# Two-layer hybrid trunk of convolution mixers, attention and gated convolutional FFN

A Trainium2 kernel in raw Bass, and a series of changes to it. Each change is traced through the code, then its result is given.

The kernel keeps 512 tokens of width 1024 in SBUF and runs two layers, each engine walking its own `Fori(0, DEPTH)` loop. The sync engine streams weight units into two `raw` buffers; ACT writes the high part and DVE the low part of each unit into four `wsp` slots, and the PE forms each product from three matmuls into PSUM. Seven normalisation events per layer pass from ACT squares in `sq` through Pool adds (none for the one square of `ckv`), a PE sum, a DVE variance, a Pool power, a DVE diagonal and a PE spread to an ACT copy. Hand-overs between engines are ordered by counting semaphores; inside the layer loop most thresholds are the layer index times a per-layer count plus an offset, with a further term in the inner loops. ACT also reloads the `rope` table twice per layer by DMA, and the sync engine stores the result at the end.

## The inputs

The reference program's inputs, by name, type and shape:

~~~text
x: float32 [1, 512, 1024]
norm_mix_pre: float32 [2, 1024]
norm_mix_post: float32 [2, 1024]
norm_ffn_pre: float32 [2, 1024]
norm_ffn_post: float32 [2, 1024]
w_in: float32 [2, 1024, 2592]
conv_a: float32 [2, 3, 256]
conv_b: float32 [2, 31, 256]
conv_b_bias: float32 [2, 256]
ln_b_gain: float32 [2, 256]
ln_b_bias: float32 [2, 256]
mla_q_norm: float32 [2, 384]
mla_kv_norm: float32 [2, 128]
w_uq: float32 [2, 384, 384]
w_ukv: float32 [2, 128, 512]
w_out: float32 [2, 1024, 1024]
w_ffn_up: float32 [2, 1024, 5632]
conv_ffn: float32 [2, 3, 5632]
w_ffn_down: float32 [2, 2816, 1024]
~~~

## The kernel

This version passes the check below. Parts that the changes do not touch are left out, as marked.

~~~python
import concourse.bass as bass
from concourse import mybir
from contextlib import ExitStack
P = 128
T = 512
TC = T // P
D = 1024
KD = D // P
DEPTH = 2
GW = 256
HEADS = 4
DH = 64
MLA_ROPE = 32
MLA_QK = DH + MLA_ROPE
Q_RANK, KV_RANK = 384, 128
D_FF = 2816
NF = D_FF // P
EPS = 1e-6
MASKED = -1e30
MOBA_SCALE = DH ** -0.5
MLA_SCALE = MLA_QK ** -0.5
CF_TAPS, SC_TAPS, FFN_TAPS = 31, 3, 3
# ... lines 23 to 27 left out
IN_COLS = KR0 + MLA_ROPE
SMALL = []
# ... lines 30 to 35 left out
NSMALL = _at
VC = {n: a for n, a, _ in SMALL}
VC["conv_ffn"] = NSMALL
NTAPROWS = FFN_TAPS * 2 * NF
HALFROWS = NTAPROWS // 2
NVEC = NSMALL + NTAPROWS
W_IN_COLS = ([CF0 + GW, CF0, CF0 + GW + P, CF0 + P]
# ... lines 43 to 47 left out
U_VAL = 8
U_KR = 11
U_UQ, U_UKV = 21, 23
U_OUT = 24
U_UP = U_OUT + KD
U_DOWN = U_UP + 2 * NF
DOWN_PARTS = ((0, 8), (8, 8), (16, 6))
NU = U_DOWN + 3 * KD
RAW, SPLIT = 2, 4
LEAD = 3
G_CF, G_QK, G_V, G_CKV, G_KR, G_CQ, G_SC = 0, 4, 8, 10, 11, 12, 15
G_MQ, G_MK, G_MV, G_PV = 21, 25, 29, 31
G_OUT = 39
G_UP = G_OUT + KD
G_DOWN = G_UP + 2 * NF
NG = G_DOWN + KD
STAT, SCORE0, PT_BANKS = 4, 5, (3, 7)
def bank_of(g):
    if G_MQ <= g < G_OUT:
        return (g - G_MQ) % 3
    return {0: g, 1: g - G_OUT, 2: g - G_UP, 3: g - G_DOWN}[(g >= G_OUT) + (g >= G_UP) + (g >= G_DOWN)] % 4
EVENTS = ["pre_mix", "ln", "ckv", "cq", "post_mix", "pre_ffn", "post_ffn"]
SQUARES = dict(pre_mix=KD, ln=2, ckv=1, cq=3, post_mix=KD, pre_ffn=KD, post_ffn=KD)
WIDTH = dict(pre_mix=D, ln=GW, ckv=KV_RANK, cq=Q_RANK, post_mix=D, pre_ffn=D, post_ffn=D)
NEV = len(EVENTS)
NSQ = sum(SQUARES.values())
NADD = sum(n - 1 for n in SQUARES.values())
def squares_before(ev):
    return sum(SQUARES[e] for e in EVENTS[:EVENTS.index(ev)])
def adds_before(ev):
    return sum(SQUARES[e] - 1 for e in EVENTS[:EVENTS.index(ev)])
N_EVAC = G_OUT + 2 * NF
N_YEVAC = 2 * KD
N_XH = 2 * KD
CF_SHARE = {3: 1, 4: 1, 5: 1, 6: 1, 7: 1, 8: 5, 9: 4, 10: 4, 11: 3, 12: 4, 13: 6}
assert sum(CF_SHARE.values()) == CF_TAPS
N_ATT = 2 * HEADS * TC
V_STEPS = 2 + 1 + (CF_TAPS - 1) + (4 + 1 + 2 + HEADS) + 2 * (1 + SC_TAPS) + 2 + N_ATT + 2 * KD + NF * (2 * FFN_TAPS)
ATT_TAIL = 4
def hybrid_trunk_kernel(nc, inp, rope_tables, out):
    f32 = mybir.dt.float32
    f32r = mybir.dt.float32r
    ALU = mybir.AluOpType
    ACT = mybir.ActivationFunctionType
    def fp(ap):
        return ap.bitcast(f32)
    with ExitStack() as ctx:
        sem_names = {}
        def sem(name):
            sem_names[name] = ctx.enter_context(nc.semaphore(name))
            return sem_names[name]
        base = -(-nc.sbuf_base // 32) * 32
        at = [base]
        def place(name, shape, dt, offset=None):
            size = 4
            for n in shape[1:]:
                size *= n
            if offset is None:
                offset = at[0]
                at[0] += -(-size // 32) * 32
            return nc.alloc_sbuf_tensor_at(name, shape, dt, offset=offset)
# ... lines 109 to 113 left out
        SLOT = 2 * T * 4
# ... lines 115 to 148 left out
        Y_SLOT = dict(a=0, b=2, c=4, d=6)
        QM, KM, VM, VL, CQN, CKVN, PT = 8, 10, 12, 14, 16, 19, 16
        def slot(n):
            return slots_at + n * SLOT
# ... lines 153 to 167 left out
        ps = ctx.enter_context(nc.psum_tensor("ps", [P, 8, T], f32))
# ... lines 169 to 193 left out
        spread_done = sem("spread_done")
        scale_done = sem("scale_done")
        cf_tanh = sem("cf_tanh")
        cf_u_set = sem("cf_u_set")
        cf_prod = sem("cf_prod")
        cf_sum = sem("cf_sum")
        cf_conv = sem("cf_conv")
        mean_done = sem("mean_done")
# ... lines 202 to 224 left out
        exp_done = sem("exp_done")
        prob_done = sem("prob_done")
        pt_done = sem("pt_done")
        pt_hi = sem("pt_hi")
        pt_ready = sem("pt_ready")
        pv_hi = sem("pv_hi")
        c_gate = sem("c_gate")
        tanh_done = sem("tanh_done")
        f_done = sem("f_done")
        f_hi = sem("f_hi")
        f_ready = sem("f_ready")
        ot_done = sem("ot_done")
        out_set = sem("out_set")
        stored = sem("stored")
        def weight_source(u, l, i=0):
            if u < U_UQ:
                if u in (U_VAL, U_VAL + 1):
                    r0 = (u - U_VAL) * 4 * P
                    v = inp["w_in"][l, r0:r0 + 4 * P, MB0 + 2 * GW:MB0 + 3 * GW]
                    return v.rearrange("(k p) n -> p k n", p=P), 4, 2 * P
                n = P if u != U_KR else MLA_QK
                if W_IN_COLS[u] == 0:
                    l = (l + DEPTH) % DEPTH
                v = inp["w_in"][l, :, W_IN_COLS[u]:W_IN_COLS[u] + n]
                return v.rearrange("(k p) n -> p k n", p=P), KD, n
            if u < U_UKV:
                c0 = (u - U_UQ) * 2 * MLA_QK
                v = inp["w_uq"][l, :, c0:c0 + 2 * MLA_QK]
                return v.rearrange("(k p) n -> p k n", p=P), 3, 2 * MLA_QK
            if u == U_UKV:
                return inp["w_ukv"][l, :, :].rearrange("(k p) n -> p k n", p=P), 1, 2 * GW
            if u < U_UP:
                m = u - U_OUT
                v = inp["w_out"][l, :, m * P:(m + 1) * P]
                return v.rearrange("(k p) n -> p k n", p=P), KD, P
            if u < U_DOWN:
                j = u - U_UP
                v = inp["w_ffn_up"][l, :, bass.ds((j % 2) * D_FF + (j // 2) * P + i * P, P)]
                return v.rearrange("(k p) n -> p k n", p=P), KD, P
            m, part = divmod(u - U_DOWN, 3)
            k0, nk = DOWN_PARTS[part]
            v = inp["w_ffn_down"][l, k0 * P:(k0 + nk) * P, bass.ds(m * P + i * P, P)]
            return v.rearrange("(k p) n -> p k n", p=P), nk, P
        def unit_elements(u):
            if u == U_KR:
                return KD * MLA_QK
            if U_UQ <= u < U_UKV:
                return 3 * 2 * MLA_QK
            return 2 * GW if u == U_UKV else KD * P
        def released(u):
            if u < U_UQ:
                return group_done, (u + 1 if u != U_VAL else u + 2), NG
            if u < U_OUT:
                return group_done, (G_MQ + 2, G_MQ + 4, G_PV)[u - U_UQ], NG
            if u < U_UP:
                return group_done, G_OUT + u - U_OUT + 1, NG
            if u < U_DOWN:
                return group_done, G_UP + u - U_UP + 1, NG
            m, part = divmod(u - U_DOWN, 3)
            return (group_done, G_DOWN + m + 1, NG) if part == 2 else (down_part, 2 * m + part + 1, 2 * KD)
        def weights(u):
            n = {True: 2 * P}.get(u in (U_VAL, U_VAL + 1), P)
            if u == U_KR:
                n = MLA_QK
            if U_UQ <= u < U_UKV:
                n = 2 * MLA_QK
            if u == U_UKV:
                n = 2 * GW
            nk = unit_elements(u) // n
            return wsp[:, u % SPLIT, :, 0:nk * n].rearrange("p s (k n) -> p s k n", n=n)
        def split_hi(act, u, l, i=0, per=0, first=False):
            n = unit_elements(u % NU)
            act.wait_ge(raw_in[u % RAW], l * (NU // RAW * 16) + i * (per // RAW * 16) + 16 * (u // RAW + 1))
            if not first and u >= SPLIT:
                s, count, step = released(u - SPLIT)
                act.wait_ge(s, l * step + i * (per if s is group_done else 2 * per // 3) + count)
            act.activation(wsp[:, u % SPLIT, 0, 0:n], raw[:, u % RAW, 0:n], ACT.Copy).then_inc(hi_done, 1)
        def split_lo(dve, u, l, i=0, per=0):
            n = unit_elements(u % NU)
            dve.wait_ge(hi_done, l * NU + i * per + u + 1)
            dve.tensor_tensor(wsp[:, u % SPLIT, 1, 0:n], raw[:, u % RAW, 0:n], fp(wsp[:, u % SPLIT, 0, 0:n]),
                              ALU.subtract).then_inc(lo_done, 1)
        def col(name, c=0):
            a = VC[name] + c
            return vec[:, a:a + 1]
        block = ctx.enter_context(nc.Block())
        @block.sync
        def _(sp):
            def load(u, l, i=0, per=0, wait=True):
                if wait:
                    sp.wait_ge(lo_done, l * NU + i * per + u - 1)
                src, nk, n = weight_source(u % NU, l if u < NU else (l + 1) % DEPTH, i)
                dst = raw[:, u % RAW, 0:nk * n].rearrange("p (k n) -> p k n", n=n)
                sp.dma_start(dst, src).then_inc(raw_in[u % RAW], 16)
            for c in range(TC):
                sp.dma_start(x_tok[:, c, :], inp["x"][0, c * P:(c + 1) * P, :]).then_inc(x_in[c], 16)
            load(0, 0, wait=False)
            load(1, 0, wait=False)
            load(2, 0)
            with sp.Fori(0, DEPTH) as l:
                for u in range(LEAD, U_UP):
                    load(u, l)
                with sp.Fori(0, NF // 2) as i:
                    for j in range(4):
                        u = U_UP + j
                        sp_u = l * NU + i * 4 + u - 1
                        src, nk, n = weight_source(u, l, i * 2)
                        dst = raw[:, u % RAW, 0:nk * n].rearrange("p (k n) -> p k n", n=n)
                        sp.wait_ge(raw_in[u % RAW], 16)
                        sp.wait_ge(lo_done, sp_u)
                        sp.dma_start(dst, src).then_inc(raw_in[u % RAW], 16)
                with sp.Fori(0, 2) as i:
                    for j in range(12):
                        u = U_DOWN + j
                        sp_u = l * NU + i * 12 + u - 1
                        src, nk, n = weight_source(u, l, i * 4)
                        dst = raw[:, u % RAW, 0:nk * n].rearrange("p (k n) -> p k n", n=n)
                        sp.wait_ge(raw_in[u % RAW], 16)
                        sp.wait_ge(lo_done, sp_u)
                        sp.dma_start(dst, src).then_inc(raw_in[u % RAW], 16)
                for u in range(NU, NU + LEAD):
                    load(u, l)
            out_v = out[0, :, :].rearrange("(c p) f -> p c f", p=P)
            for k in range(KD):
                sp.wait_ge(out_set, k + 1)
                sp.dma_start(out_v[:, :, k * P:(k + 1) * P], out_tok[:, :, k * P:(k + 1) * P]).then_inc(stored, 16)
            sp.wait_ge(rope_in, 16 * (2 * DEPTH + 1))
            sp.wait_ge(stored, 16 * KD)
        @block.tensor
        def _(pe):
            def product(dst, a, b, start, stop):
                pe.matmul(dst, a[0], b[0], start=start, stop=False, skip_group_check=True)
                pe.matmul(dst, a[0], b[1], start=False, stop=False, skip_group_check=True)
                return pe.matmul(dst, a[1], b[0], start=False, stop=stop, skip_group_check=True)
            def weights_ready(u, l, i=0, per=0):
                pe.wait_ge(lo_done, l * NU + i * per + u + 1)
            def dense(g, u, bank, rhs, l, m=P, c0=0):
                w = weights(u)
                nk = len(rhs)
                for k in range(nk):
                    last = product(ps[0:m, bank, :], (w[:, 0, k, c0:c0 + m], w[:, 1, k, c0:c0 + m]), rhs[k],
                                   k == 0, k == nk - 1)
                last.then_inc(group_done, 1)
            def pair(tile, rows_=slice(0, P)):
                return tile[rows_, 0, :], tile[rows_, 1, :]
            x_pairs = [(xn[:, k, 0, :], xn[:, k, 1, :]) for k in range(KD)]
            def bank_free(l, count):
                pe.wait_ge(evac, l * N_EVAC + count)
            def stat(ev, l):
                n, e = SQUARES[ev], EVENTS.index(ev)
                if n > 1:
                    pe.wait_ge(add_done, l * NADD + adds_before(ev) + n - 1)
                else:
                    pe.wait_ge(sq_done, l * NSQ + squares_before(ev) + n)
                if e:
                    pe.wait_ge(scale_done, l * NEV + e)
                for c in range(TC):
                    last = pe.matmul(ps[:, STAT, c:c + 1], sq[:, 0, c * P:(c + 1) * P], ones[:, 0:1],
                                     start=True, stop=True)
                last.then_inc(stat_done, 1)
            def spread(ev, l):
                pe.wait_ge(diag_done, l * NEV + EVENTS.index(ev) + 1)
                pe.matmul(ps[:, STAT, :], ones[:, :], diag[:, :, :].rearrange("p c t -> p (c t)"),
                          start=True, stop=True).then_inc(spread_done, 1)
            def together(units, groups, l, ready):
                for u in units:
                    weights_ready(u, l)
                for k in range(KD):
                    ready(k)
                    for u, g in zip(units, groups):
                        w = weights(u)
                        last = product(ps[:, bank_of(g), :], (w[:, 0, k, :], w[:, 1, k, :]), x_pairs[k],
                                       k == 0, k == KD - 1)
                        if k == KD - 1:
                            last.then_inc(group_done, 1)
            pe.wait_ge(ident_set, 6)
            for k in range(KD):
# ... lines 402 to 408 left out
            pe.wait_ge(rows_in, 16 * (len(SMALL) + 2))
            for l0 in range(DEPTH):
                for t, (n, c0) in enumerate(((NSMALL, 0), (HALFROWS, NSMALL), (HALFROWS, NSMALL + HALFROWS))):
                    last = pe.transpose(ps[:, 5 + l0, c0:c0 + n], rows[0:n, l0, t, :], ident[0:n, 0:n])
                last.then_inc(vt_done, 1)
            with pe.Fori(0, DEPTH) as l:
                together([0, 1, 2], [0, 1, 2], l, lambda k: pe.wait_ge(xl_done, l * N_XH + k + 1))
                weights_ready(3, l)
# ... lines 417 to 419 left out
                for g in range(4, G_MQ):
                    if g in (G_V, G_V + 1):
                        weights_ready(U_VAL + 1, l)
                        bank_free(l, g - 3)
                        for h in range(2):
                            c = 2 * (g - G_V) + h
                            for k in range(KD):
                                w = weights(U_VAL + k // 4)
                                xk = [xn[:, k, s, c * P:(c + 1) * P] for s in range(2)]
                                last = product(ps[:, bank_of(g), h * GW:(h + 1) * GW], xk,
                                               (w[:, 0, k % 4, :], w[:, 1, k % 4, :]), k == 0, k == KD - 1)
                        last.then_inc(group_done, 1)
                    else:
                        weights_ready(g, l)
                        bank_free(l, g - 3)
                        dense(g, g, bank_of(g), x_pairs, l, m=MLA_QK if g == G_KR else P)
                    if g == 13:
                        pe.wait_ge(cf_conv, l + 1)
                        pe.wait_ge(cf_sum, (l + 1) * (CF_TAPS - 1))
                        pe.wait_ge(scale_done, l * NEV + 1)
                        for c in range(2):
                            last = pe.matmul(ps[:, STAT, :], ones[:, :], cf_out[:, c, :], start=c == 0, stop=c == 1)
# ... lines 442 to 454 left out
                def projection_bank(g):
                    bank_free(l, g - 2 if g - G_MQ >= 3 else G_MQ)
# ... lines 457 to 469 left out
                for half in range(2):
                    g = G_MV + half
                    projection_bank(g)
                    for j in range(2):
                        c = 2 * half + j
                        last = product(ps[:, bank_of(g), j * GW:(j + 1) * GW],
                                       [hid[:, CKVN, s, c * P:(c + 1) * P] for s in range(2)],
                                       [wkv[:, s, :, DH:2 * DH] for s in range(2)], True, True)
                    last.then_inc(group_done, 1)
                def scores(t):
                    h, c = divmod(t, TC)
# ... lines 481 to 496 left out
                def transposes(t):
                    c = t % TC
                    pe.wait_ge(prob_done, l * N_ATT + t + 1)
                    if t >= 2:
                        pe.wait_ge(pt_ready, l * N_ATT + t - 1)
                    for kc in range(c + 1):
                        last = pe.transpose(ps[:, PT_BANKS[t % 2], kc * P:(kc + 1) * P],
                                            prob[:, t % 2, kc * P:(kc + 1) * P], ident[:, :])
                    last.then_inc(pt_done, 1)
                def values(h):
                    g = G_PV + h
                    pe.wait_ge(pt_ready, l * N_ATT + TC * h + TC)
                    projection_bank(g)
                    v = vm if h < HEADS else vl
                    c0 = (h % HEADS) // 2 * P
                    for kc in range(TC):
                        last = product(ps[:, bank_of(g), kc * P:T], [v[:, s, kc, c0:c0 + P] for s in range(2)],
                                       [pt[:, s, kc, kc * P:T] for s in range(2)], kc == 0, kc == TC - 1)
                    last.then_inc(group_done, 1)
                pe.wait_ge(qk_ready, l * 8 + 4)
                for t in range(N_ATT + ATT_TAIL):
# ... lines 518 to 544 left out
                with pe.Fori(0, 2) as i:
                    for j in range(12):
# ... lines 547 to 554 left out
                        for k in range(nk):
                            last = product(ps[:, m, :], (w[:, 0, k, :], w[:, 1, k, :]), pair(hid[:, k0 + k]),
                                           k0 + k == 0, k0 + k == NF - 1)
                        last.then_inc(group_done if part == 2 else down_part, 1)
                stat("post_ffn", l)
                spread("post_ffn", l)
            for k in range(KD):
                pe.wait_ge(x_done, KD + (DEPTH * 2 - 1) * KD + k + 1)
                if k >= 4:
                    pe.wait_ge(out_set, k - 3)
                for c in range(TC):
                    last = pe.transpose(ps[:, k % 4, c * P:(c + 1) * P], x[:, k, c * P:(c + 1) * P], ident[:, :])
                last.then_inc(ot_done, 1)
        @block.gpsimd
        def _(pool):
            pool.memset(ident[:, :], 0.0).then_inc(ident_set, 1)
            pool.memset(causal[:, :], 0.0).then_inc(ident_set, 1)
            pool.memset(ones[:, :], 1.0).then_inc(ident_set, 1)
            pool.wait_ge(ident_set, 3)
            pool.affine_select(out=ident[:, :], in_=ident[:, :], compare_op=ALU.not_equal, fill=1.0, base=0,
                               pattern=[[-1, P]], channel_multiplier=1).then_inc(ident_set, 1)
            pool.affine_select(out=causal[:, T - P:T], in_=causal[:, T - P:T], compare_op=ALU.is_ge, fill=MASKED,
                               base=0, pattern=[[-1, P]], channel_multiplier=1).then_inc(ident_set, 1)
            pool.memset(power[:, :], -0.5).then_inc(ident_set, 1)
            def sums(ev, l):
                for k in range(1, SQUARES[ev]):
                    pool.wait_ge(sq_done, l * NSQ + squares_before(ev) + k + 1)
                    if k > 1:
                        pool.wait_ge(add_done, l * NADD + adds_before(ev) + k - 1)
                    pool.tensor_tensor(sq[:, 0, :], sq[:, 0, :], sq[:, 1, :], ALU.add).then_inc(add_done, 1)
                pool.wait_ge(var_done, l * NEV + EVENTS.index(ev) + 1)
                pool.tensor_tensor(rstd[:, :], var[:, :], power[:, :], ALU.pow).then_inc(rstd_done, 1)
            pool.wait_ge(ident_set, 6)
            with pool.Fori(0, DEPTH) as l:
                sums("pre_mix", l)
                for j in range(1, CF_TAPS):
                    pool.wait_ge(cf_prod, l * CF_TAPS + j + 1)
                    if j > 1:
                        pool.wait_ge(cf_sum, l * (CF_TAPS - 1) + j - 1)
                    pool.tensor_tensor(cf_out[:, 1, :], cf_out[:, 1, :], cf_tmp[:, j % 2, :], ALU.add)\
                        .then_inc(cf_sum, 1)
                sums("ln", l)
                sums("ckv", l)
                sums("cq", l)
                sums("post_mix", l)
                sums("pre_ffn", l)
                sums("post_ffn", l)
        @block.vector
        def _(dve):
            class Steps:
                n, base = 0, 0
                def mark(self, ins):
                    ins.then_inc(v_step, 1)
                    self.n += 1
                def wait(self):
                    dve.wait_ge(v_step, self.base + self.n)
            st = Steps()
            for k in range(KD):
                dve.wait_ge(xt_done, k + 1)
                dve.tensor_copy(x[:, k, :], ps[:, k % 4, :]).then_inc(x_done, 1)
            for l0 in range(DEPTH):
                dve.wait_ge(vt_done, l0 + 1)
                dve.tensor_copy(vec_all[:, l0, :], ps[:, 5 + l0, 0:NVEC]).then_inc(vec_all_set, 1)
            for u in range(LEAD):
                split_lo(dve, u, 0)
            def event_var(ev, l):
                dve.wait_ge(stat_done, l * NEV + EVENTS.index(ev) + 1)
                dve.tensor_scalar(var[:, :], ps[:, STAT, 0:TC], 1.0 / WIDTH[ev], EPS, ALU.mult, ALU.add)\
                   .then_inc(var_done, 1)
            def event_diag(ev, l):
                dve.wait_ge(rstd_done, l * NEV + EVENTS.index(ev) + 1)
                dve.tensor_tensor(diag[:, :, :], ident[:, :].unsqueeze(1).to_broadcast([P, TC, P]),
                                  rstd[:, :].unsqueeze(2).to_broadcast([P, TC, P]), ALU.mult)\
                   .then_inc(diag_done, 1)
            def scale_ready(ev, l):
                dve.wait_ge(scale_done, l * NEV + EVENTS.index(ev) + 1)
            def group_ready(g, l):
                dve.wait_ge(group_done, l * NG + g + 1)
            def normed_lo(name, k, n, l):
                dve.wait_ge(xh_done, l * N_XH + n + 1)
                dve.scalar_tensor_tensor(xn[:, k, 1, :], x[:, k, :], col(name, k), fp(xn[:, k, 0, :]),
                                         ALU.mult, ALU.subtract).then_inc(xl_done, 1)
            def own(s, count):
                dve.wait_ge(s, count)
            with dve.Fori(0, DEPTH) as l:
                st.base, st.n = l * V_STEPS, 0
                dve.wait_ge(vec_all_set, 2)
                dve.tensor_copy(vec[:, :], vec_all[:, l, :]).then_inc(vec_set, 1)
                dve.memset(cf_u[:, :, 0:CF_TAPS - 1], 0.0)
                st.mark(dve.memset(sc_u[:, 0:SC_TAPS - 1], 0.0))
                own(vec_set, l + 1)
# ... lines 646 to 648 left out
                event_var("pre_mix", l)
                dve.wait_ge(rstd_done, l * NEV + 1)
                dve.tensor_copy(rstd_mix[:, :], rstd[:, :])
                event_diag("pre_mix", l)
                scale_ready("pre_mix", l)
                def ev_count(g):
                    return l * N_EVAC + g + 1
                def scaled(dst, g, rows_=slice(0, P)):
                    dve.tensor_tensor(dst, ps[rows_, bank_of(g), :], scale_main[rows_, :], ALU.mult)\
                       .then_inc(evac, 1)
                    own(evac, ev_count(g))
                def rotate(e, shuf, half, rows_, g):
                    mask = [(j + half) % (2 * half) if j < 2 * half else j for j in range(32)]
                    src = ps[rows_, bank_of(g), :]
                    dve.tensor_tensor(e, src, rope[rows_, 0, :], ALU.mult)
                    dve.stream_shuffle(shuf, src, mask).then_inc(evac, 1)
                    own(evac, ev_count(g))
                    st.mark(dve.tensor_tensor(shuf, shuf, rope[rows_, 1, :], ALU.mult))
                    st.wait()
                    return dve.tensor_tensor(e, e, shuf, ALU.add)
                def rot_lo(n):
                    dve.wait_ge(rot_hi, l * 8 + n + 1)
                    if n < 4:
                        dst, e = hid[:, (QM, KM, QM + 1, KM + 1)[n]], mb_rot[:, n % 2, :]
                    else:
                        dst, e = xn[0:MLA_QK, n - 4], ml_rot[0:MLA_QK, n % 2, :]
                    dve.tensor_tensor(dst[:, 1, :], e, fp(dst[:, 0, :]), ALU.subtract).then_inc(qk_ready, 1)
                cf_j = 0
                for g in range(G_MQ):
# ... lines 678 to 727 left out
                    elif G_QK <= g < G_V:
                        n = g - G_QK
                        if n == 0:
                            dve.wait_ge(rope_in, l * 32 + 16)
                            st.mark(dve.tensor_tensor(rope[:, :, :], rope[:, :, :],
                                                      scale_main[:, :].unsqueeze(1).to_broadcast([P, 2, T]),
# ... lines 734 to 753 left out
                    elif g == G_KR:
                        r = slice(DH, MLA_QK)
                        dve.wait_ge(rope_in, l * 32 + 32)
                        own(qk_ready, l * 8 + 4)
                        st.mark(rotate(mb_rot[r, 0, :], mb_shuf[r, :], 16, r, g))
# ... lines 759 to 856 left out
                def head_rows(h):
                    return slice(DH * (h % 2), DH * (h % 2) + DH)
# ... lines 859 to 901 left out
                def update(k, ev, n):
                    st.mark(dve.tensor_tensor(y[:, k, 1, :], y[:, k, 1, :], scale_aux[:, :], ALU.mult))
                    st.wait()
                    dve.tensor_tensor(x[:, k, :], x[:, k, :], y[:, k, 1, :], ALU.add).then_inc(x_done, 1)
                    own(x_done, KD + l * 2 * KD + n + 1)
# ... lines 907 to 922 left out
                def taps(dst, src, w, last):
                    st.mark(dve.tensor_scalar(dst, src[:, 0:T], w(0), None, ALU.mult))
                    for j in range(1, FFN_TAPS):
                        st.wait()
                        ins = dve.scalar_tensor_tensor(dst, src[:, j:j + T], w(j), dst, ALU.mult, ALU.add)
                        if j == FFN_TAPS - 1 and last is not None:
                            ins.then_inc(last, 1)
                        else:
                            st.mark(ins)
                def hidden_lo(p):
                    dve.wait_ge(f_hi, l * NF + p + 1)
                    dve.tensor_tensor(hid[:, p, 1, :], c_v[:, :], fp(hid[:, p, 0, :]), ALU.subtract)\
                       .then_inc(f_ready, 1)
                def ffn_body(i, first):
                    for jj in range(2):
                        p = i * 2 + jj
                        for half, (e, cc) in enumerate(((e_g, c_g), (e_v, c_v))):
                            j = 2 * jj + half
                            u = U_UP + j + LEAD
                            if not (first and j == 0):
                                dve.wait_ge(hi_done, l * NU + i * 4 + u + 1)
                                dve.tensor_tensor(wsp[:, u % SPLIT, 1, :], raw[:, u % RAW, :],
                                                  fp(wsp[:, u % SPLIT, 0, :]), ALU.subtract).then_inc(lo_done, 1)
                            dve.wait_ge(group_done, l * NG + i * 4 + G_UP + j + 1)
                            dve.tensor_tensor(e[:, FFN_TAPS - 1:], ps[:, j, :], scale_main[:, :], ALU.mult)\
                               .then_inc(evac, 1)
                            if half == 0 and not (first and jj == 0):
                                hidden_lo(p - 1)
                            own(evac, l * N_EVAC + i * 4 + G_OUT + j + 1)
                            def w(k):
                                a = VC["conv_ffn"] + k * 2 * NF + half * NF
                                return vec[:, bass.ds(p + a, 1)]
                            if half and not (first and jj == 0):
                                own(f_ready, l * NF + p)
                            taps(cc[:, :], e, w, c_gate if half == 0 else None)
                        dve.wait_ge(tanh_done, l * NF + p + 1)
                        st.mark(dve.scalar_tensor_tensor(th[:, :], th[:, :], 1.0, c_g[:, :], ALU.add, ALU.mult))
# ... lines 960 to 971 left out
                with dve.Fori(0, 2) as i:
                    for j in range(12):
                        u = U_DOWN + j + LEAD
                        dve.wait_ge(hi_done, l * NU + i * 12 + u + 1)
                        dve.tensor_tensor(wsp[:, u % SPLIT, 1, :], raw[:, u % RAW, :],
                                          fp(wsp[:, u % SPLIT, 0, :]), ALU.subtract).then_inc(lo_done, 1)
                event_var("post_ffn", l)
                event_diag("post_ffn", l)
                scale_ready("post_ffn", l)
                for k in range(KD):
                    update(k, "post_ffn", KD + k)
                assert st.n == V_STEPS, st.n
        @block.scalar
        def _(act):
            act.preload_act_table_set("exp_and_others")
            for name, a, n in SMALL:
                v = inp[name]
                if len(v.shape) == 3:
                    v = v.rearrange("l j f -> l (j f)")
                act.dma_start(rows[a:a + n, :, 0, :], v.rearrange("l (r c) -> r l c", c=P)).then_inc(rows_in, 16)
            v = inp["conv_ffn"].rearrange("l j f -> l (j f)")
            for t in range(2):
                act.dma_start(rows[0:HALFROWS, :, 1 + t, :],
                              v[:, t * HALFROWS * P:(t + 1) * HALFROWS * P].rearrange("l (r c) -> r l c", c=P))\
                   .then_inc(rows_in, 16)
            rope_v = [r.rearrange("s p t -> p s t") for r in rope_tables]
            act.dma_start(rope[:, :, :], rope_v[0]).then_inc(rope_in, 16)
            for u in range(LEAD):
                split_hi(act, u, 0, first=True)
            def square(ev, k, src, l):
                if k == 0 and ev != EVENTS[0]:
                    act.wait_ge(stat_done, l * NEV + EVENTS.index(ev))
                elif k >= 2:
                    act.wait_ge(add_done, l * NADD + adds_before(ev) + k - 1)
                act.activation(sq[:, min(k, 1), :], src, ACT.Square).then_inc(sq_done, 1)
            def copy_scale(ev, dst, l):
                act.wait_ge(spread_done, l * NEV + EVENTS.index(ev) + 1)
                act.activation(dst[:, :], ps[:, STAT, :], ACT.Copy).then_inc(scale_done, 1)
            def group_ready(g, l):
                act.wait_ge(group_done, l * NG + g + 1)
            def normed_hi(name, k, n, ev, l):
                act.wait_ge(x_done, l * 2 * KD + n + 1)
                act.activation(xn[:, k, 0, :], x[:, k, :], ACT.Copy, scale=col(name, k)).then_inc(xh_done, 1)
            with act.Fori(0, DEPTH) as l:
                act.wait_ge(vec_set, l + 1)
                for k in range(KD):
                    normed_hi("norm_mix_pre", k, k, "pre_mix", l)
                    square("pre_mix", k, x[:, k, :], l)
                split_hi(act, 3, l)
                copy_scale("pre_mix", scale_main, l)
                def rot_hi_part(n):
                    act.wait_ge(rot_done, l * 8 + n + 1)
                    if n < 4:
                        dst, e = hid[:, (QM, KM, QM + 1, KM + 1)[n]], mb_rot[:, n % 2, :]
                    else:
                        dst, e = xn[0:MLA_QK, n - 4], ml_rot[0:MLA_QK, n % 2, :]
                    act.activation(dst[:, 0, :], e, ACT.Copy).then_inc(rot_hi, 1)
                cf_j = 0
                for g in range(G_MQ):
# ... lines 1031 to 1038 left out
                    for _ in range(CF_SHARE.get(g, 0)):
# ... lines 1040 to 1045 left out
                        if j > 2:
                            act.wait_ge(cf_sum, l * (CF_TAPS - 1) + j - 2)
                        act.activation(cf_tmp[:, j % 2, :], cf_u[:, 1, j:j + T], ACT.Copy,
                                       scale=col("conv_b", 2 * j + 1)).then_inc(cf_prod, 1)
# ... lines 1050 to 1055 left out
                    if g == G_V:
                        act.wait_ge(rot_done, l * 8 + 4)
                        act.dma_start(rope[:, :, :], rope_v[1]).then_inc(rope_in, 16)
                    if g == G_KR:
                        act.wait_ge(kr_done, l + 1)
# ... lines 1061 to 1107 left out
                for s in range(2):
                    act.activation(xn[DH:MLA_QK, HEADS:2 * HEADS, s, :],
                                   fp(kr[DH:MLA_QK, s, :]).unsqueeze(1).to_broadcast([MLA_ROPE, HEADS, T]),
                                   ACT.Copy).then_inc(kr_spread, 1)
                act.dma_start(rope[:, :, :], rope_v[0]).then_inc(rope_in, 16)
                for t in range(N_ATT + ATT_TAIL):
                    if t < N_ATT:
# ... lines 1115 to 1152 left out
                def hidden_hi(p):
                    act.wait_ge(f_done, l * NF + p + 1)
                    act.activation(hid[:, p, 0, :], c_v[:, :], ACT.Copy).then_inc(f_hi, 1)
                def split_up(i, j):
                    u = U_UP + j + LEAD
                    act.wait_ge(raw_in[u % RAW], l * (NU // RAW * 16) + i * 32 + 16 * (u // RAW + 1))
                    act.wait_ge(group_done, l * NG + i * 4 + G_UP + j)
                    act.activation(wsp[:, u % SPLIT, 0, :], raw[:, u % RAW, :], ACT.Copy).then_inc(hi_done, 1)
                def ffn_body(i, first):
                    for jj in range(2):
                        p = i * 2 + jj
                        if not (first and jj == 0):
                            split_up(i, 2 * jj)
                            hidden_hi(p - 1)
                        split_up(i, 2 * jj + 1)
                        act.wait_ge(c_gate, l * NF + p + 1)
                        act.activation(th[:, :], c_g[:, :], ACT.Tanh, scale=0.5).then_inc(tanh_done, 1)
# ... lines 1170 to 1173 left out
                for m in range(KD):
                    for part in range(3):
                        u = U_DOWN + 3 * m + part + LEAD
                        act.wait_ge(raw_in[u % RAW], l * (NU // RAW * 16) + 16 * (u // RAW + 1))
                        if part == 0:
                            act.wait_ge(group_done, l * NG + G_DOWN + m)
                        else:
                            act.wait_ge(down_part, l * 2 * KD + 2 * m + part)
                        act.activation(wsp[:, u % SPLIT, 0, :], raw[:, u % RAW, :], ACT.Copy).then_inc(hi_done, 1)
                    group_ready(G_DOWN + m, l)
                    square("post_ffn", m, ps[:, m % 4, :], l)
# ... lines 1185 to 1191 left out
_INS = ["x", "norm_mix_pre", "norm_mix_post", "norm_ffn_pre", "norm_ffn_post", "w_in", "conv_a", "conv_b",
        "conv_b_bias", "ln_b_gain", "ln_b_bias", "mla_q_norm", "mla_kv_norm", "w_uq", "w_ukv", "w_out",
        "w_ffn_up", "conv_ffn", "w_ffn_down"]
ROPE_THETA = 500000.0
def rope_table(dim, first, period, np):
    half = dim // 2
    inv = (1.0 / (np.float32(ROPE_THETA) ** (np.arange(0, dim, 2, dtype=np.float32) / np.float32(dim))))
    ang = np.arange(T, dtype=np.float32)[:, None] * inv.astype(np.float32)[None, :]
    table = np.zeros((2, P, T), np.float32)
    table[0] = 1.0
    for p0 in range(first, P, period):
        for j in range(dim):
            table[0, p0 + j] = np.cos(ang[:, j % half])
            table[1, p0 + j] = np.sin(ang[:, j % half]) * np.float32(-1.0 if j < half else 1.0)
    return table
def kernel(**inputs):
# ... lines 1208 to 1212 left out
    def dram(name, a):
        arrays[name] = a
        return nc.dram_tensor(name, a.shape, mybir.dt.from_np(a.dtype), kind="ExternalInput").ap()
    inp = {name: dram(f"in_{name}", np.ascontiguousarray(inputs[name])) for name in _INS}
    tables = [dram("rope_moba", rope_table(DH // 4, 0, DH, np)), dram("rope_mla", rope_table(MLA_ROPE, DH, P, np))]
    out = nc.dram_tensor("out_x", (1, T, D), mybir.dt.float32, kind="ExternalOutput").ap()
# ... lines 1219 to 1222 left out
~~~

## The check

Each version is built for the chip and then run in the instruction-level simulator with its race detector on. The run must end, and the outputs must be finite and agree with the reference within bounds. A version can fail by a data race (a PSUM bank conflict among them), a semaphore race, a deadlock, NaN or inf, wrong values, a read of memory that it has not written, or a refusal by the build. The simulator fills memory that was never written with NaN and refuses most reads of bytes that still belong to an earlier tile.

## Change 1, to the kernel above

~~~diff
--- before.py
+++ after.py
@@ -295,8 +295,9 @@
         def split_hi(act, u, l, i=0, per=0, first=False):
             n = unit_elements(u % NU)
             act.wait_ge(raw_in[u % RAW], l * (NU // RAW * 16) + i * (per // RAW * 16) + 16 * (u // RAW + 1))
-            if not first and u >= SPLIT:
-                s, count, step = released(u - SPLIT)
+            if not first:
+                s, count, step = (released(u - SPLIT) if u >= SPLIT
+                                  else (group_done, 0, NG))
                 act.wait_ge(s, l * step + i * (per if s is group_done else 2 * per // 3) + count)
             act.activation(wsp[:, u % SPLIT, 0, 0:n], raw[:, u % RAW, 0:n], ACT.Copy).then_inc(hi_done, 1)
         def split_lo(dve, u, l, i=0, per=0):
@@ -376,8 +377,7 @@
                     pe.wait_ge(add_done, l * NADD + adds_before(ev) + n - 1)
                 else:
                     pe.wait_ge(sq_done, l * NSQ + squares_before(ev) + n)
-                if e:
-                    pe.wait_ge(scale_done, l * NEV + e)
+                pe.wait_ge(scale_done, l * NEV + e)
                 for c in range(TC):
                     last = pe.matmul(ps[:, STAT, c:c + 1], sq[:, 0, c * P:(c + 1) * P], ones[:, 0:1],
                                      start=True, stop=True)
@@ -579,8 +579,7 @@
             def sums(ev, l):
                 for k in range(1, SQUARES[ev]):
                     pool.wait_ge(sq_done, l * NSQ + squares_before(ev) + k + 1)
-                    if k > 1:
-                        pool.wait_ge(add_done, l * NADD + adds_before(ev) + k - 1)
+                    pool.wait_ge(add_done, l * NADD + adds_before(ev) + k - 1)
                     pool.tensor_tensor(sq[:, 0, :], sq[:, 0, :], sq[:, 1, :], ALU.add).then_inc(add_done, 1)
                 pool.wait_ge(var_done, l * NEV + EVENTS.index(ev) + 1)
                 pool.tensor_tensor(rstd[:, :], var[:, :], power[:, :], ALU.pow).then_inc(rstd_done, 1)
@@ -999,7 +998,7 @@
             for u in range(LEAD):
                 split_hi(act, u, 0, first=True)
             def square(ev, k, src, l):
-                if k == 0 and ev != EVENTS[0]:
+                if k == 0:
                     act.wait_ge(stat_done, l * NEV + EVENTS.index(ev))
                 elif k >= 2:
                     act.wait_ge(add_done, l * NADD + adds_before(ev) + k - 1)
~~~

The change extends four conditional waits to cases that skipped them: `split_hi` on `group_done` for units below `SPLIT`, `stat` on `scale_done`, `sums` on `add_done`, and `square` on `stat_done`. Two things are to be checked: whether each `l`-based threshold is reached by increments that do not depend on the waiting instruction, and whether `group_done` at `l * NG` covers the last reader of the `wsp` slot that unit 3 overwrites.

`group_done` gains NG = 99 per layer, and ACT passes `group_ready(G_DOWN + m, l)` with m = 7, count 99, inside layer 0. The DVE runs `event_var("post_ffn", l)` (`stat_done` 7) and `scale_ready("post_ffn", l)` (`scale_done` 7) before its `update` calls lift `x_done` to 17. In layer 1 `normed_hi` waits for 17 ahead of the first `square`, and the layer 1 squares feed `stat`. In `sums` the threshold at k = 1 counts only adds that the Pool issued earlier. With l = 0 the other three thresholds are 0. No waiter needs its own increment.

Unit 3 writes `wsp` slot 3 % 4 = 3. Its last occupant in layer 0 is unit 99, which is `U_DOWN` + 23, so m = 7 and part 2. `released` gives it `G_DOWN + m + 1` = 99 on `group_done`, the increment carried by that group's last matmul. Matmuls complete in program order, so `l * NG` = 99 in layer 1 stands after every layer 0 read of the slot.

Verdict: it passes the check.

Result: the version passed the check.

## Change 2, on top of change 1

~~~diff
--- before.py
+++ after.py
@@ -349,7 +349,6 @@
             for k in range(KD):
                 sp.wait_ge(out_set, k + 1)
                 sp.dma_start(out_v[:, :, k * P:(k + 1) * P], out_tok[:, :, k * P:(k + 1) * P]).then_inc(stored, 16)
-            sp.wait_ge(rope_in, 16 * (2 * DEPTH + 1))
             sp.wait_ge(stored, 16 * KD)
         @block.tensor
         def _(pe):
@@ -579,7 +578,8 @@
             def sums(ev, l):
                 for k in range(1, SQUARES[ev]):
                     pool.wait_ge(sq_done, l * NSQ + squares_before(ev) + k + 1)
-                    pool.wait_ge(add_done, l * NADD + adds_before(ev) + k - 1)
+                    if k > 1:
+                        pool.wait_ge(add_done, l * NADD + adds_before(ev) + k - 1)
                     pool.tensor_tensor(sq[:, 0, :], sq[:, 0, :], sq[:, 1, :], ALU.add).then_inc(add_done, 1)
                 pool.wait_ge(var_done, l * NEV + EVENTS.index(ev) + 1)
                 pool.tensor_tensor(rstd[:, :], var[:, :], power[:, :], ALU.pow).then_inc(rstd_done, 1)
@@ -998,7 +998,7 @@
             for u in range(LEAD):
                 split_hi(act, u, 0, first=True)
             def square(ev, k, src, l):
-                if k == 0:
+                if k == 0 and ev != EVENTS[0]:
                     act.wait_ge(stat_done, l * NEV + EVENTS.index(ev))
                 elif k >= 2:
                     act.wait_ge(add_done, l * NADD + adds_before(ev) + k - 1)
~~~

The change removes the sync engine's closing wait on `rope_in` and restores the guards on the `add_done` wait in `sums` and the `stat_done` wait in `square`. Two things are to be checked: whether every `rope` load is known to be complete when the kernel ends, and whether the first `pre_mix` write of `sq` in a layer is ordered after the previous layer's `stat` reads.

`rope_in` rises by 16 for each of five loads of `rope` on ACT's queue: one before the loop, and in each of two layers one at `G_V` and one after the `kr_spread` copies. The total is 80. The remaining waits are the DVE's `l * 32 + 16` and `l * 32 + 32`, which are 16, 48, 32 and 64. The last reload would be awaited by `l * 32 + 16` at l = 2, and no such layer runs. ACT issues that DMA and moves on, and the sync engine now ends on `stored` alone. No engine is ordered after the step from 64 to 80, so the program ends with that increment unobserved. Nothing in `out` depends on this reload, so the stored numbers are not at stake; the check's end-of-program rule is broken.

The second place holds. In layer 1 `normed_hi` waits for `x_done` 17 before `square` writes `sq[:, 0, :]`. That count comes from an `update` behind `event_var("post_ffn", l)`, which waited for `stat_done` 7, the layer 0 reads' completion. The semaphore race on `rope_in` remains.

Verdict: it fails with a semaphore race.

Result: the version failed with a semaphore race.

~~~text
SemaphoreRace: The program ends on core 0 but no engine of the core is ordered after these semaphore increments. Wait for each on core 0 before the program ends (a plain Pool drain also waits for Pool's own DMAs):
  semaphore $106 rope_in: Activation (I-5734) (incremented it to 80)
~~~

## Change 3, on top of change 1

~~~diff
--- before.py
+++ after.py
@@ -588,8 +588,7 @@
                 sums("pre_mix", l)
                 for j in range(1, CF_TAPS):
                     pool.wait_ge(cf_prod, l * CF_TAPS + j + 1)
-                    if j > 1:
-                        pool.wait_ge(cf_sum, l * (CF_TAPS - 1) + j - 1)
+                    pool.wait_ge(cf_sum, l * (CF_TAPS - 1) + j - 1)
                     pool.tensor_tensor(cf_out[:, 1, :], cf_out[:, 1, :], cf_tmp[:, j % 2, :], ALU.add)\
                         .then_inc(cf_sum, 1)
                 sums("ln", l)
~~~

The change makes the pool wait on `cf_sum` before every tap's add, including `j == 1`, where the threshold is `l * (CF_TAPS - 1)`. Two things are to be checked: whether earlier layers' adds alone bring `cf_sum` to that threshold, and whether the first add into `cf_out[:, 1, :]` is ordered after the writes of both its operands.

The Pool loop `for j in range(1, CF_TAPS)` issues 30 adds per layer, and each carries `.then_inc(cf_sum, 1)`. At j = 1 the new threshold is `l * 30 + 0`: 0 in layer 0 and 30 in layer 1. The 30 adds of layer 0 stand ahead of the layer 1 wait in the Pool's own program, and none waits on anything after it. The PE's wait for `(l + 1) * (CF_TAPS - 1)` uses the same count of 30 per layer. The threshold is met by earlier layers alone.

For the operands, `pool.wait_ge(cf_prod, l * CF_TAPS + j + 1)` still stands directly above. `CF_SHARE` sums to 31, so a layer has 31 taps, and at j = 1 the Pool waits for the second product of this layer. The printed ACT line writes tap 1 into `cf_tmp[:, 1, :]` and counts on `cf_prod`. Thirty adds over 31 taps leave tap 0 as the start value in `cf_out[:, 1, :]`, and ACT's strict FIFO puts it ahead of tap 1. Both writes are counted before the add.

Verdict: it passes the check.

Result: the version passed the check.

## Change 4, to the kernel above

~~~diff
--- before.py
+++ after.py
@@ -579,8 +579,7 @@
             def sums(ev, l):
                 for k in range(1, SQUARES[ev]):
                     pool.wait_ge(sq_done, l * NSQ + squares_before(ev) + k + 1)
-                    if k > 1:
-                        pool.wait_ge(add_done, l * NADD + adds_before(ev) + k - 1)
+                    pool.wait_ge(add_done, l * NADD + adds_before(ev) + k - 1)
                     pool.tensor_tensor(sq[:, 0, :], sq[:, 0, :], sq[:, 1, :], ALU.add).then_inc(add_done, 1)
                 pool.wait_ge(var_done, l * NEV + EVENTS.index(ev) + 1)
                 pool.tensor_tensor(rstd[:, :], var[:, :], power[:, :], ALU.pow).then_inc(rstd_done, 1)
~~~

The change makes `sums` wait on `add_done` before every add, including `k == 1`, where the threshold is `l * NADD + adds_before(ev)`. Two things are to be checked: whether that threshold equals the number of adds the pool has already issued at each event and layer, and whether the `sq_done` wait orders the first add after both squares it reads from `sq`.

The Pool calls `sums` in the order of `EVENTS`, and an event with n squares issues n - 1 adds: 7, 1, 0, 2, 7, 7 and 7, which is NADD = 31. `adds_before` is therefore 0, 7, 8, 8, 10, 17 and 24. At k = 1 the threshold is `l * 31` plus that number, exactly the adds already issued on this queue; `ckv` has an empty range and never waits on `add_done`. Those earlier adds need nothing from the waiting one. In layer 0 `pre_mix` waits for 0, and in layer 1 for 31, all of layer 0's adds. The threshold is always reached.

`square` writes `sq[:, min(k, 1), :]`, so k = 0 fills half 0 and k = 1 fills half 1, each with one increment of `sq_done`. At k = 1 the Pool still waits first for `l * NSQ + squares_before(ev) + 2`, that is 2 for `pre_mix` and 32 for `post_ffn` in layer 0. ACT's queue is strict FIFO and the increment fires on completion, so both halves have landed before the add reads them.

Verdict: it passes the check.

Result: the version passed the check.
